# A change to a kernel

A Trainium2 kernel in Tile. Each change is traced through the code before it is run; then its result is given, and at the end why.

## The inputs

From the reference program:

~~~python
D_MODEL = 1024
BATCH = 1
SEQ = 256
DEPTH = 2
HEAD_DIM = 64
GLA_HEADS = 4
GLA_DK = 64
GLA_DV = 128
GLA_GATE_RANK = 16
GLA_GATE_NORM = 16.0
GLA_CHUNK = 64
MOBA_HEADS = 4
MOBA_BLOCK = 256
MOBA_TOPK = 3
MOBA_Q_CHUNK = 16
DSA_HEADS = 4
DSA_TOPK = 256
IDX_HEADS = 8
IDX_DIM = 64
DSA_Q_CHUNK = 64
ROPE_THETA = 500000.0
ROPE_FRACTION = 4
MIX_WIDTH = GLA_HEADS * GLA_DV + MOBA_HEADS * HEAD_DIM + DSA_HEADS * HEAD_DIM
N_EXPERTS = 16
N_GROUPS = 4
EXPERTS_PER_GROUP = N_EXPERTS // N_GROUPS
TOP_K = 2
D_FF = 512
DN_ALPHA = (2 * DEPTH) ** 0.25
DN_BETA = (8 * DEPTH) ** -0.25
LN_EPS = 1e-5
RMS_EPS = 1e-6
IN_WIDTHS = (
    GLA_HEADS * GLA_DK, GLA_HEADS * GLA_DK, GLA_HEADS * GLA_DV, GLA_GATE_RANK, GLA_HEADS * GLA_DV,
    MOBA_HEADS * HEAD_DIM, MOBA_HEADS * HEAD_DIM, MOBA_HEADS * HEAD_DIM,
    DSA_HEADS * HEAD_DIM, DSA_HEADS * HEAD_DIM, DSA_HEADS * HEAD_DIM,
    IDX_HEADS * IDX_DIM, IDX_DIM, IDX_HEADS,
)
IN_WIDTH = sum(IN_WIDTHS)
def setup_inputs(seed: int = 0) -> dict:
    key = jax.random.key(seed)
    ks = jax.random.split(key, 16)
    f32 = jnp.float32
    def normal(k, shape, scale):
        return jax.random.normal(k, shape, f32) * scale
    x = normal(ks[0], (BATCH, SEQ, D_MODEL), 1.0)
    offsets = jax.random.randint(ks[1], (BATCH, 1), 0, 4096, dtype=jnp.int32)
    positions = offsets + jnp.arange(SEQ, dtype=jnp.int32)[None, :]
    w_in = normal(ks[2], (DEPTH, D_MODEL, IN_WIDTH), D_MODEL ** -0.5)
    gla_gate_up = normal(ks[3], (DEPTH, GLA_GATE_RANK, GLA_HEADS * GLA_DK), GLA_GATE_RANK ** -0.5)
    gla_gate_bias = normal(ks[4], (DEPTH, GLA_HEADS * GLA_DK), 0.1)
    gla_norm_gain = 1.0 + normal(ks[5], (DEPTH, GLA_DV), 0.01)
    w_out = normal(ks[6], (DEPTH, MIX_WIDTH, D_MODEL), MIX_WIDTH ** -0.5 * DN_BETA)
    ln_mix_g = 1.0 + normal(ks[7], (DEPTH, D_MODEL), 0.01)
    ln_mix_b = normal(ks[8], (DEPTH, D_MODEL), 0.01)
    router_w = normal(ks[9], (D_MODEL, N_EXPERTS), D_MODEL ** -0.5)
    router_bias = normal(ks[10], (N_EXPERTS,), 0.01)
    w_expert_gate = normal(ks[11], (DEPTH, N_EXPERTS, D_MODEL, D_FF), D_MODEL ** -0.5)
    w_expert_up = normal(ks[12], (DEPTH, N_EXPERTS, D_MODEL, D_FF), D_MODEL ** -0.5)
    w_expert_down = normal(ks[13], (DEPTH, N_EXPERTS, D_FF, D_MODEL), D_FF ** -0.5 * DN_BETA)
    ln_ffn_g = 1.0 + normal(ks[14], (DEPTH, D_MODEL), 0.01)
    ln_ffn_b = normal(ks[15], (DEPTH, D_MODEL), 0.01)
    return {'x': x, 'positions': positions, 'w_in': w_in, 'gla_gate_up': gla_gate_up,
            'gla_gate_bias': gla_gate_bias, 'gla_norm_gain': gla_norm_gain, 'w_out': w_out,
            'ln_mix_g': ln_mix_g, 'ln_mix_b': ln_mix_b, 'router_w': router_w,
            'router_bias': router_bias, 'w_expert_gate': w_expert_gate,
            'w_expert_up': w_expert_up, 'w_expert_down': w_expert_down,
            'ln_ffn_g': ln_ffn_g, 'ln_ffn_b': ln_ffn_b}
def setup_inputs(seed=0):
    import zlib
    import numpy as np
    out = dict(_drawn_inputs(seed))
    spreads = {}
    factors = {'gla_norm_gain': 16.294}
    for name, (base, spread) in spreads.items():
        noise = np.random.default_rng([zlib.crc32(name.encode()), seed]).standard_normal(out[name].shape)
        drawn = base * np.exp(spread * noise) if base else spread * noise
        out[name] = __import__('jax').numpy.asarray(drawn.astype(out[name].dtype))
    for name, factor in factors.items():
        out[name] = (out[name] * factor).astype(out[name].dtype)
    return out
~~~

## The kernel

This version passes the check below. Parts that the changes do not touch are left out, as marked.

~~~python
import math
from contextlib import ExitStack
import concourse.bass as bass
import concourse.tile as tile
from concourse import mybir
from concourse._compat import with_exitstack
F32 = mybir.dt.float32
F32R = mybir.dt.float32r
BF = mybir.dt.bfloat16
I32 = mybir.dt.int32
AF = mybir.ActivationFunctionType
OP = mybir.AluOpType
AX = mybir.AxisListType
P = 128
D = 1024
KT = D // P
L = 256
NT = L // P
DEPTH = 2
IN_W = 3672
E = 16
FF = 512
CAP = 64
ALPHA = (2 * DEPTH) ** 0.25
LN_EPS = 1e-5
RMS_EPS = 1e-6
BIG = 1e30
SENT = -3e38
THETA = 500000.0
TWO_PI = 2.0 * math.pi
CHUNKS = {"I": ([(3088, 584)], (3, 3, 2), (292, 292)), "GV": ([(512, 528)], (3, 3, 2), (264, 264)),
          "GK": ([(0, 512)], (4, 4), (512,)), "S": ([(2320, 512)], (4, 4), (512,)),
          "V": ([(2064, 256), (2832, 256)], (4, 4), (512,)), "M": ([(1552, 512)], (4, 4), (512,)),
          "GG": ([(1040, 512)], (4, 4), (512,))}
ORDER = ("I", "M", "V", "GV", "S", "GK", "GG")
OUT_ORDER = (6, 4, 0, 2)
NFEED = 15
N_T1 = 6
N_T2 = 18
N_T4 = 8
N_SM = 12
N_WS = 3
N_LAST = 2
N_WARM = 8
N_WARM2 = 6
N_DVE = 768
N_P0 = 256
class Order:
    HOP = 100.0
    FAR = 170.0
    NEAR = {"PE": 0.0, "ACT": 0.0, "DVE": 125.0, "POOL": 100.0}
    SETS = {AF.Exp: 0, AF.Ln: 1, AF.Sigmoid: 2, AF.Silu: 3, AF.Sin: 4}
    def __init__(self, nc):
        self.nc = nc
        self.clk = {"PE": 0.0, "ACT": 0.0, "DVE": 0.0, "POOL": 0.0}
        self.ready = {}
        self.banks = [0.0] * 8
        self.held = {}
        self.tasks = []
        self.table = None
        self.pe = _Lane(self, nc.tensor, "PE")
        self.act = _Lane(self, nc.scalar, "ACT")
        self.dve = _Lane(self, nc.vector, "DVE")
        self.pool = _Lane(self, nc.gpsimd, "POOL")
    def when(self, aps):
        return max([self.ready[a.tensor.name][0] for a in aps if a.tensor.name in self.ready], default=0.0) + self.HOP
    def note(self, lane, cost, ins, outs):
# ... lines 68 to 79 left out
    def mark(self, name, lane):
        self.ready[name] = (self.clk[lane], lane)
    def take(self, name):
        self.banks.remove(min(self.banks))
        self.held[name] = 0.0
    def free(self, *aps):
        for a in aps:
            self.banks.append(self.held.pop(a.tensor.name))
    def due(self, want):
        if want is None:
            return 0.0
        if isinstance(want, int):
# ... lines 92 to 97 left out
        if callable(want):
            return 0.0 if want() else None
        if isinstance(want, list):
            return self.when(want)
        return self.when([want])
    def spawn(self, gen):
        t = [gen, None]
        if self._step(t):
            self.tasks.append(t)
    def _step(self, t):
        try:
            t[1] = next(t[0])
            return True
        except StopIteration:
            return False
    def poll(self):
        moved = True
        while moved:
            moved = False
            for t in list(self.tasks):
                d = self.due(t[1])
                if d is not None and d <= self.clk["PE"]:
                    if not self._step(t):
                        self.tasks.remove(t)
                    moved = True
                    break
    def run(self, backbone=None):
        b = [backbone, None]
        alive = backbone is not None
        while alive or (backbone is None and self.tasks):
            self.poll()
            if alive:
                d = self.due(b[1])
                if d is not None and d <= self.clk["PE"]:
                    alive = self._step(b)
                    continue
            dues = [self.due(t[1]) for t in self.tasks + ([b] if alive else [])]
            dues = [d for d in dues if d is not None]
            if not self.tasks and not alive:
                break
            assert dues, "nothing can go on"
            self.clk["PE"] = max(self.clk["PE"], min(dues))
class _Lane:
    def __init__(self, order, eng, lane):
        self.o, self.e, self.lane = order, eng, lane
    def cost(self, name, out, ins, kw):
        def free(a):
            n = 1
            for s in a.shape[1:]:
                n *= s
            return n
# ... lines 149 to 169 left out
        def call(*a, **kw):
            aps = [x for x in list(a) + list(kw.values()) if isinstance(x, bass.AP)]
            out = kw.get("out", a[0] if a else None)
            ins = [x for x in aps if x is not out and x is not kw.get("accum_out")]
            outs = [out] + ([kw["accum_out"]] if "accum_out" in kw else [])
            cost = self.cost(name, out, ins, kw)
            if name == "activation" and a[2] in self.o.SETS and self.o.SETS[a[2]] != self.o.table:
                self.o.table = self.o.SETS[a[2]]
                cost += 1283.0
            self.o.note(self.lane, cost, ins, outs)
            return fn(*a, **kw)
        return call
@with_exitstack
def trunk_kernel(ctx, tc, x, positions, w_in, gate_up, gate_bias, norm_gain, w_out, ln_mix_g, ln_mix_b,
                 router_w, router_bias, w_eg, w_eu, w_ed, ln_ffn_g, ln_ffn_b, out, manual=True, dbg=None):
    nc = tc.nc
    cp = ctx.enter_context(tc.tile_pool(name="cp", bufs=1))
    fp = ctx.enter_context(tc.tile_pool(name="fp", bufs=NFEED))
    wp = ctx.enter_context(tc.tile_pool(name="wp", bufs=1))
    pp = ctx.enter_context(tc.tile_pool(name="pp", bufs=8, space=bass.MemoryType.PSUM))
    ctx.enter_context(tc.manual_schedule())
    od = Order(nc)
    pe, act, dve, pool = od.pe, od.act, od.dve, od.pool
    def dram(a, off, *dims):
        return bass.AP(tensor=a.tensor, offset=a.offset + off, ap=[list(d) for d in dims])
    def bank(name="ps"):
        b = pp.tile([P, 512], F32, name=name, tag="ps")
        od.take(b.tensor.name)
        return b
    def t2(name, shape=(P, 512), dt=F32):
        return wp.tile(list(shape), dt, name=name, tag="t2", bufs=N_T2)
    def t4(name, shape, dt=F32):
        return wp.tile(list(shape), dt, name=name, tag="t4", bufs=N_T4)
    def t1(name, shape, dt=F32):
        return wp.tile(list(shape), dt, name=name, tag="t1", bufs=N_T1)
    def sm(name, n, dt=F32, parts=P):
        return wp.tile([parts, n], dt, name=name, tag="sm", bufs=N_SM)
    def hT4(name, dt):
        return t4(name, (P, 4, L), dt)
    specs = []
    def w_cols(arr, layer, rows, width, r0, nk, cols):
        o = 0
        res = []
        for c, n in cols:
            res.append(((slice(0, nk), slice(o, o + n)), dram(arr, layer * rows * width + r0 * P * width + c,
                                                              [width, P], [P * width, nk], [1, n])))
            o += n
        return res, nk, o
    def w_pair(arr, l, p, rows, width, r0, nk):
        res = []
        for i in range(2):
            res.append(((slice(i * nk, i * nk + nk), slice(0, width)),
                        dram(arr, (l * E + 2 * p + i) * rows * width + r0 * P * width,
                             [width, P], [P * width, nk], [1, width])))
        return res, 2 * nk, width
    for l in range(DEPTH):
        for key in ORDER:
            cols, groups, _ = CHUNKS[key]
            k0 = 0
            for i, nk in enumerate(groups):
                specs.append(((l, key, i), w_cols(w_in, l, D, IN_W, k0, nk, cols)))
                k0 += nk
        for k0 in OUT_ORDER:
            specs.append(((l, "O", k0), w_cols(w_out, l, D, D, k0, 2, [(0, D)])))
        for p in range(E // 2):
            for nm, arr in (("g", w_eg), ("u", w_eu)):
                for i in range(4):
                    specs.append(((l, nm, p, i), w_pair(arr, l, p, D, FF, 2 * i, 2)))
            for k in range(4):
                specs.append(((l, "d", p, k), w_pair(w_ed, l, p, FF, D, k, 1)))
    feed = {}
    issued = [0]
    extra = {(l, nm, 1, i) for l in range(DEPTH) for nm, i in (("g", 1), ("g", 3), ("u", 1), ("u", 3))}
    def more_extra(l):
        for key, (parts, nk, w) in specs:
            if key in extra and key[0] == l:
                ts = [t2("wx") for _ in range(nk)]
                for (ks, cs), src in parts:
                    for i in range(ks.start, ks.stop):
                        nc.sync.dma_start(ts[i], src[:, i - ks.start])
                feed[key] = ts
    def more(n=1):
        for _ in range(n):
            while issued[0] < len(specs) and specs[issued[0]][0] in extra:
                issued[0] += 1
            if issued[0] >= len(specs):
                return
            key, (parts, nk, w) = specs[issued[0]]
            issued[0] += 1
            t = fp.tile([P, nk, w], F32, name="wf", tag="wf")
            for (ks, cs), src in parts:
                nc.sync.dma_start(t[:, ks, cs], src)
            feed[key] = t
    def tap(name, ap):
        if dbg is not None and name in dbg:
            nc.sync.dma_start(dbg[name], ap)
    h = []
    for t in range(NT):
        z = t4("h", (P, D))
        for n in range(2):
            nc.sync.dma_start(z[:, 512 * n:512 * n + 512], dram(x, t * P * D + 512 * n, [D, P], [1, 512]))
        h.append(z)
    def lnvec(arr, l, name):
        g = t4(name, (P, D))
        nc.gpsimd.dma_start(g[0:1], dram(arr, l * D, [D, 1], [1, D]))
        nc.gpsimd.partition_broadcast(g, g[0:1])
        return g
    more(2)
    posi = cp.tile([P, NT], I32, name="posi")
    nc.scalar.dma_start(posi, dram(positions, 0, [1, P], [P, NT]))
    lnr = t1("lnr", (6 * KT + DEPTH, P))
    rw = cp.tile([P, KT, E], F32, name="rw")
    rb = cp.tile([P, E], F32, name="rb")
    gup = cp.tile([17, 256], F32, name="gup")
    def gate_weights(l):
        nc.sync.dma_start(gup[0:16], dram(gate_up, l * 16 * 256, [256, 16], [1, 256]))
        nc.sync.dma_start(gup[16:17], dram(gate_bias, l * 256, [256, 1], [1, 256]))
    for i, (arr, l) in enumerate(((ln_mix_g, 0), (ln_mix_b, 0), (ln_mix_g, 1), (ln_mix_b, 1),
                                  (ln_ffn_g, 0), (ln_ffn_b, 0))):
        nc.sync.dma_start(lnr[i * KT:(i + 1) * KT], dram(arr, l * D, [P, KT], [1, P]))
    nc.sync.dma_start(lnr[6 * KT:6 * KT + DEPTH], dram(norm_gain, 0, [P, DEPTH], [1, P]))
    more(1)
    nc.sync.dma_start(rw, dram(router_w, 0, [E, P], [P * E, KT], [1, E]))
    nc.sync.dma_start(rb, dram(router_bias, 0, [0, P], [1, E]))
    more(1)
    gate_weights(0)
    more(2)
    more(NFEED - 6)
    ones = cp.tile([P, P], F32, name="ones")
    nc.gpsimd.memset(ones, 1.0)
    ident = cp.tile([P, P], F32, name="ident")
    nc.gpsimd.affine_select(out=ident, in_=ones, pattern=[[-1, P]], compare_op=OP.is_equal, fill=0.0,
                            base=0, channel_multiplier=1)
    madd = cp.tile([P, L], F32, name="madd")
# ... lines 304 to 306 left out
    triu = cp.tile([P, P], F32, name="triu")
# ... lines 308 to 310 left out
    trium = cp.tile([P, P], I32, name="trium")
    nc.gpsimd.tensor_copy(trium, triu)
    strict = cp.tile([P, P], BF, name="strict")
# ... lines 314 to 317 left out
    ones_b = cp.tile([P, P], BF, name="ones_b")
    nc.gpsimd.tensor_copy(ones_b, ones)
    iota = cp.tile([P, CAP], F32, name="iota")
    nc.gpsimd.iota(iota, pattern=[[1, CAP]], base=0, channel_multiplier=0, allow_small_or_imprecise_dtypes=True)
    pref = cp.tile([P, E], F32, name="pref")
    nc.gpsimd.iota(pref, pattern=[[-1, E]], base=E, channel_multiplier=0, allow_small_or_imprecise_dtypes=True)
    below = cp.tile([P, 4, 4], I32, name="below")
# ... lines 325 to 328 left out
    mhalf = cp.tile([P, 8], F32, name="mhalf")
    nc.gpsimd.memset(mhalf, -0.5)
    rc = cp.tile([P, NT, 16], F32, name="rc")
    rs = cp.tile([P, NT, 2, 8], F32, name="rs")
    def trig_tables():
        def free():
            return od.clk["DVE"] <= od.clk["PE"] + 300
        yield free
        posf = sm("posf", NT)
        dve.tensor_copy(posf, posi)
        ang = sm("ang", 32)
        ang3 = ang.rearrange("p (s t j) -> p s t j", s=2, t=NT)
        for j in range(8):
            dve.tensor_scalar(ang3[:, 0, :, j], posf, THETA ** (-j / 8.0), None, op0=OP.mult)
        yield free
        turns = sm("turns", 16)
        dve.tensor_scalar(turns, ang[:, 0:16], 1.0 / TWO_PI, None, op0=OP.mult)
        turni = sm("turni", 16, I32)
        dve.tensor_copy(turni, turns)
        dve.tensor_copy(turns, turni)
        yield free
        rest = TWO_PI
        for bits in (5, 9, 10, 24):
            m, ex = math.frexp(rest)
            c = math.floor(m * 2 ** bits) / 2 ** bits * 2.0 ** ex if bits < 24 else rest
            rest -= c
            dve.scalar_tensor_tensor(ang[:, 0:16], turns, -c, ang[:, 0:16], op0=OP.mult, op1=OP.add)
        yield free
        wrap = sm("wrap", 32)
        def wrapped(a, n):
            dve.tensor_scalar(wrap[:, 0:n], a, math.pi, -TWO_PI, op0=OP.is_gt, op1=OP.mult)
            dve.tensor_add(a, a, wrap[:, 0:n])
        wrapped(ang[:, 0:16], 16)
        yield free
        dve.tensor_scalar(wrap[:, 0:16], ang[:, 0:16], -math.pi, TWO_PI, op0=OP.is_lt, op1=OP.mult)
        dve.tensor_add(ang[:, 0:16], ang[:, 0:16], wrap[:, 0:16])
        yield free
        dve.tensor_scalar(ang[:, 16:32], ang[:, 0:16], math.pi / 2, None, op0=OP.add)
        wrapped(ang[:, 16:32], 16)
        dve.tensor_scalar(ang, ang, 3.1415925, -3.1415925, op0=OP.min, op1=OP.max)
        yield ang
        trig = sm("trig", 32)
        act.activation(trig, ang, AF.Sin)
        yield trig
        trig4 = trig.rearrange("p (s t j) -> p s t j", s=2, t=NT)
        for i in range(2):
            dve.tensor_copy(rc[:, :, 8 * i:8 * i + 8], trig4[:, 1])
        dve.tensor_scalar(rs[:, :, 0], trig4[:, 0], -1.0, None, op0=OP.mult)
        dve.tensor_copy(rs[:, :, 1], trig4[:, 0])
    def mm(o, a, b, start=True, stop=True):
        pe.matmul(o, a, b, start=start, stop=stop, skip_group_check=True)
    def tr(o, i):
        pe.transpose(o, i, ident[:i.shape[0], :i.shape[0]])
    cols = cp.tile([P, 6 * KT + DEPTH], F32, name="cols")
    lnT = cols[:, 0:6 * KT].rearrange("p (l g k) -> p l g k", l=3, g=2)
    rwc = cp.tile([P, KT, E], F32, name="rwc")
    rbe = cp.tile([P, E], F32, name="rbe")
# ... lines 386 to 398 left out
        b_ = bank("rw")
# ... lines 400 to 408 left out
    def rope(y, off, nh, t):
        v = y[:, off:off + nh * 64].rearrange("p (h d) -> p h d", d=64)
        sw = bass.AP(tensor=y.tensor, offset=y.offset + off + 8, ap=[y.ap[0], [64, nh], [-8, 2], [1, 8]])
        ra = wp.tile([P, 128], F32, name="ra", tag="rp", bufs=2)[:, 0:nh * 16].rearrange("p (h j) -> p h j", h=nh)
        rb_ = wp.tile([P, 128], F32, name="rb", tag="rp", bufs=2)[:, 0:nh * 16].rearrange("p (h j) -> p h j", h=nh)
        dve.tensor_mul(ra, v[:, :, 0:16], rc[:, t, None, :].to_broadcast([P, nh, 16]))
        dve.tensor_mul(rb_.rearrange("p h (a j) -> p h a j", a=2), sw,
                       rs[:, t, None, :, :].to_broadcast([P, nh, 2, 8]))
        dve.tensor_add(v[:, :, 0:16], ra, rb_)
    def warm(n):
        b_ = bank("warm")
        for i in range(n):
            mm(b_[:, 0:L], ident, madd)
        od.free(b_)
    def split(ps, hi, lo, eng=dve, scale=None):
        if scale is not None:
            act.activation(hi, ps, AF.Copy, scale=scale)
            eng.scalar_tensor_tensor(lo, ps, scale, hi.bitcast(F32), op0=OP.mult, op1=OP.subtract)
            return
        act.activation(hi, ps, AF.Copy)
        eng.tensor_sub(lo, ps, hi.bitcast(F32))
    class Pieces:
        def __init__(self, plan, ahead):
            self.plan, self.ahead, self.made, self.i, self.j = plan, ahead, {}, 0, 0
            self.left = {}
            for key, _, _, _ in plan:
                self.left[key] = self.left.get(key, 0) + 1
# ... lines 436 to 449 left out
        def next(self):
            self.fill()
            r = self.made.pop(self.j)
            self.j += 1
            return r
    def ln_stats(z, mv, st=None):
        if st is None:
            st = sm("st", 12).rearrange("p (a b) -> p a b", a=2)
            for i in range(2):
                dve.bn_stats(st[:, i], z[:, 512 * i:512 * i + 512])
        dve.bn_aggr(mv[:, 0:2], st)
        dve.tensor_scalar(mv[:, 2:3], mv[:, 1:2], LN_EPS, None, op0=OP.add)
        pool.tensor_tensor(mv[:, 3:4], mv[:, 2:3], mhalf[:, 0:1], op=OP.pow)
    def softmax_pv(st, qkT, vt, v0, madds, mixed):
# ... lines 464 to 503 left out
        b_ = bank("pv")
# ... lines 505 to 515 left out
        yield b_
        mixed.extend(t2("mx", (P, 2, L), F32R) for _ in range(2))
        split(pv, *mixed)
        od.free(b_)
        st.add("mix%d" % v0)
    def weight_pieces(l):
        plan = []
        for key in ORDER:
            _, groups, cols = CHUNKS[key]
            for i, nk in enumerate(groups):
                plan += [((l, key, i), kk, cols[0] * j, n) for kk in range(nk) for j, n in enumerate(cols)]
        for k0 in OUT_ORDER:
            plan += [((l, "O", k0), kk, 512 * n, 512) for kk in range(2) for n in range(2)]
        return Pieces(plan, N_WS)
    def halves(l):
        return [hT4("hhi", F32R) for _ in range(2)], [hT4("hlo", F32R) for _ in range(2)]
    def split_t(l, t, z, hhi, hlo, affine):
        for kk in range(2):
# ... lines 534 to 538 left out
            yield b_
            src = b3
            if affine is not None:
                src = t2("hT", (P, 4, P))
                for k in range(4):
                    g_, c_ = (lnT[:, affine, i, 4 * kk + k:4 * kk + k + 1] for i in range(2))
                    if t == 0 or kk == 1:
                        act.activation(src[:, k], b3[:, k], AF.Identity, scale=g_, bias=c_)
                    else:
                        dve.tensor_scalar(src[:, k], b3[:, k], g_, c_, op0=OP.mult, op1=OP.add)
            split(src, hhi[kk][:, :, t * P:(t + 1) * P], hlo[kk][:, :, t * P:(t + 1) * P],
                  pool if affine is not None and t == 0 else dve)
            od.mark(f"hT{l}{t}{kk}", "POOL" if affine is not None and t == 0 else "DVE")
            od.free(b_)
    pieces = weight_pieces(0)
    hhi, hlo = halves(0)
    for t in range(NT):
        od.spawn(split_t(0, t, h[t], hhi, hlo, None))
    pieces.fill()
    od.spawn(trig_tables())
    for l in range(DEPTH):
        done = set()
        lnv = []
        def project(widths, res, groups=((0,), (1,), (2,), (3,), (4,), (5,), (6,), (7,))):
            yield 2 * len(widths)
            ps = [[bank("pj") for _ in widths] for _ in range(NT)]
            for ks in groups:
                ws = []
                for t in range(NT):
                    sl = slice(t * P, (t + 1) * P)
                    for k in ks:
                        yield f"hT{l}{t}{k // 4}"
                        ah, al = hhi[k // 4][:, k % 4, sl], hlo[k // 4][:, k % 4, sl]
                        for j, wd in enumerate(widths):
                            if t == 0:
                                ws.append(pieces.next())
                            hi, lo = ws[(k - ks[0]) * len(widths) + j]
                            o = ps[t][j][:, 0:wd]
                            mm(o, ah, hi, start=k == 0, stop=False)
                            mm(o, ah, lo, start=False, stop=False)
                            mm(o, al, hi, start=False, stop=k == KT - 1)
                            yield None
            res.extend(ps)
        smadd = []
        cmadd = [madd[:, P:], madd]
        def indexer(ps):
            qiT = t4("qiT", (P, 4, L))
            kiT = t1("kiT", (P, L))
            yqs, yks, wi = [], [], []
            for t in range(NT):
                yq = t2("yq")
                yk = wp.tile([P, P], F32, name="yk", tag="yk", bufs=2)
                w_ = sm("wi", 8)
                act.activation(yq[:, 0:292], ps[t][0][:, 0:292], AF.Copy)
                act.activation(yq[:, 292:512], ps[t][1][:, 0:220], AF.Copy)
                dve.tensor_copy(yk[:, 0:64], ps[t][1][:, 220:284])
                dve.tensor_scalar(w_, ps[t][1][:, 284:292], 8.0 ** -0.5, None, op0=OP.mult)
                od.free(*ps[t])
                yqs.append(yq)
                yks.append(yk)
                wi.append(w_)
            for t in range(NT):
                yield yqs[t]
# ... lines 602 to 607 left out
            for t in range(NT):
                tr(b_[:, t * P:(t + 1) * P], yks[t])
            act.activation(kiT, b_[:, 0:L], AF.Copy)
            od.free(b_)
            for t in range(NT):
# ... lines 613 to 616 left out
                for a in range(4):
                    tr(b3[:, a], yqs[t][:, a * P:(a + 1) * P])
                act.activation(qiT[:, :, t * P:(t + 1) * P], b3, AF.Copy)
                od.free(b_)
            yield [qiT, kiT]
# ... lines 622 to 731 left out
        def linear(bq, bk):
# ... lines 733 to 771 left out
            S = []
# ... lines 773 to 845 left out
        def values(ps):
            for t in range(NT):
                v = t2("v")
                act.activation(v, ps[t][0], AF.Copy)
                od.free(ps[t][0])
                vt.append(v)
            done.add("v")
            yield vt
        mixS, mixM, mixG = [], [], []
        def attend(key, deps, res, v0, madds, mixed):
            yield lambda: all(d in done for d in deps)
            yield [res[0]] + list(madds) + vt
            yield from softmax_pv(done, res[0], vt, v0, madds, mixed)
        def gated(ps):
            sgs = []
            for t in range(NT):
                sg = t2("sg", (P, 4, P))
                act.activation(sg, ps[t][0].rearrange("p (h n) -> p h n", h=4), AF.Silu)
                od.free(ps[t][0])
                sgs.append(sg)
            yield lambda: "og" in done
            for t in range(NT):
                yield sgs[t]
                dve.tensor_mul(og[t], og[t], sgs[t])
            mixG.extend(hT4("mxG", F32R) for _ in range(2))
            for t in range(NT):
                yield og[t]
# ... lines 873 to 877 left out
                yield b_
                split(b3, mixG[0][:, :, t * P:(t + 1) * P], mixG[1][:, :, t * P:(t + 1) * P], scale=cols[:, 6 * KT + l:6 * KT + l + 1])
                od.free(b_)
            done.add("mixG")
            act.activation(sm("warm", 1), mhalf[:, 0:1], AF.Sigmoid)
        po = []
        def out_mm(t, n, ah, al, w, first, last):
            sl = slice(t * P, (t + 1) * P)
            mm(po[t][n], ah[:, sl], w[0], start=first, stop=False)
            mm(po[t][n], ah[:, sl], w[1], start=False, stop=False)
            mm(po[t][n], al[:, sl], w[0], start=False, stop=last)
        def backbone():
            sq_, mq_ = [], []
            seen = set()
            for i, key in enumerate(ORDER):
# ... lines 893 to 895 left out
                else:
                    yield from project(CHUNKS[key][2], r, *((((0, 1, 2), (3, 4, 5), (6, 7)),) if i == 0 else ()))
                seen.add(key)
                if key == "I":
                    od.spawn(indexer(r))
# ... lines 901 to 903 left out
                elif key == "GK":
                    od.spawn(linear(*r))
                elif key == "S":
                    od.spawn(qk(r, sq_, "S"))
                elif key == "M":
                    od.spawn(qk(r, mq_, "M"))
                elif key == "V":
                    od.spawn(values(r))
                else:
                    od.spawn(gated(r))
                if key in "SV" and "S" in seen and "V" in seen:
                    od.spawn(attend("S", ("S", "sel", "v"), sq_, 256, smadd, mixS))
                if key in "MV" and "M" in seen and "V" in seen:
                    od.spawn(attend("M", ("M", "v"), mq_, 0, cmadd, mixM))
            n_done = 0
            lnv.extend((lnvec(ln_mix_g, l, "g1"), lnvec(ln_mix_b, l, "b1")))
            for k0 in OUT_ORDER:
                if k0 == 6:
                    yield lambda: "mix256" in done
                    yield mixS
                elif k0 == 4:
                    yield lambda: "mix0" in done
                    yield mixM
                else:
                    yield lambda: "mixG" in done
                    yield mixG
                if not po:
                    yield 4
                    po.extend([bank("po") for _ in range(2)] for _ in range(NT))
                    late = []
                for kk in range(2):
                    k = k0 + kk
                    if k >= 6:
                        ah, al = (m[:, k - 6] for m in mixS)
                    elif k >= 4:
                        ah, al = (m[:, k - 4] for m in mixM)
                    else:
                        ah, al = (m[:, k] for m in mixG)
                    for n in range(2):
                        w = pieces.next()
                        for t in range(NT if n_done < KT - N_LAST else 1):
                            out_mm(t, n, ah, al, w, n_done == 0, n_done == KT - 1)
                        if n_done >= KT - N_LAST:
                            late.append((n, ah, al, w, n_done == KT - 1))
                        yield None
                    n_done += 1
            od.spawn(mixed_in(0))
            for n, ah, al, w, last in late:
                out_mm(1, n, ah, al, w, False, last)
                yield None
# ... lines 954 to 956 left out
        def mixed_in(t):
            if not zT:
                zT.extend(hT4("zT", F32) for _ in range(2))
            for n in range(2):
                yield po[t][n]
                zs = h[t][:, 512 * n:512 * n + 512]
                dve.scalar_tensor_tensor(zs, zs, ALPHA, po[t][n], op0=OP.mult, op1=OP.add)
                od.free(po[t][n])
            ln_stats(h[t], mvs[t])
            dve.tensor_scalar(mvs[t][:, 4:5], mvs[t][:, 0:1], mvs[t][:, 3:4], -1.0, op0=OP.mult, op1=OP.mult)
            for kk in range(2):
# ... lines 968 to 970 left out
                for k in range(4):
                    tr(b3[:, k], h[t][:, (4 * kk + k) * P:(4 * kk + k + 1) * P])
                act.activation(zT[kk][:, :, t * P:(t + 1) * P], b3, AF.Copy)
                od.free(b_)
            yield 1
            pls[t] = bank("lg")
            for k in range(KT):
                mm(pls[t][:, 0:E], zT[k // 4][:, k % 4, t * P:(t + 1) * P], rwc[:, k],
                   start=k == 0, stop=k == KT - 1)
        od.run(backbone())
        for i in range(2):
            tap(f"mS{l}{i}", mixS[i].bitcast(F32))
            tap(f"mM{l}{i}", mixM[i].bitcast(F32))
            tap(f"mG{l}{i}", mixG[i].bitcast(F32))
        od.run()
        more_extra(l)
        g1, b1 = lnv
        lg = sm("lg", 32)
        for t in range(NT):
            dve.scalar_tensor_tensor(lg[:, t * E:(t + 1) * E], pls[t][:, 0:E], mvs[t][:, 3:4], rbe,
                                     op0=OP.mult, op1=OP.add)
            od.free(pls[t])
        sc = sm("sc", 32)
        act.activation(sc, lg, AF.Sigmoid)
        for t in range(NT):
            act.activation(h[t], h[t], AF.Identity, scale=mvs[t][:, 3:4], bias=mvs[t][:, 4:5])
        z = [t4("z", (P, D)) for _ in range(NT)]
        for t in range(NT):
            pool.tensor_mul(z[t], h[t], g1)
            pool.tensor_add(z[t], z[t], b1)
            tap(f"hm{l}{t}", z[t])
        warm(N_WARM)
        sel = sm("sel", 32)
        sel3 = sel.rearrange("p (t e) -> p t e", t=NT)
        sel4 = sel.rearrange("p (g e) -> p g e", e=4)
        dve.tensor_add(sel3, sc.rearrange("p (t e) -> p t e", t=NT), rb[:, None, :].to_broadcast([P, NT, E]))
        sums = sm("sums", 48).rearrange("p (g n) -> p g n", n=6)
        dve.tensor_add(sums[:, :, 0:2], sel4[:, :, 0:2], sel4[:, :, 2:4])
        dve.tensor_add(sums[:, :, 2:4], sel4[:, :, 0::2], sel4[:, :, 1::2])
        rev = bass.AP(tensor=sel.tensor, offset=sel.offset + 3, ap=[sel.ap[0], [4, 8], [-1, 2]])
        dve.tensor_add(sums[:, :, 4:6], sel4[:, :, 0:2], rev)
        gt, ge = (t1(nm, (P, 8, 4, 4)) for nm in ("gt", "ge"))
        xa, xj = (sel4[:, :, :, None].to_broadcast([P, 8, 4, 4]), sel4[:, :, None, :].to_broadcast([P, 8, 4, 4]))
        gs = sm("gs", 8)
        gs3 = gs.rearrange("p (t g) -> p t g", t=NT)
        dve.tensor_reduce(gs, sums, AX.X, OP.max)
        dve.tensor_tensor(gt, xj, xa, op=OP.is_gt)
        top = sm("top", 2 * NT)
        dve.tensor_reduce(top[:, 0:NT], gs3, AX.X, OP.max)
        dve.tensor_tensor(ge, xj, xa, op=OP.is_ge)
        at = sm("at", 8)
# ... lines 1022 to 1024 left out
        dve.copy_predicated(gt, below[:, None].to_broadcast([P, 8, 4, 4]), ge)
        dve.tensor_reduce(top[:, NT:], at3, AX.X, OP.max)
        rank = sm("rank", 32)
        dve.tensor_reduce(rank.rearrange("p (g e) -> p g e", e=4), gt, AX.X, OP.add)
        dve.tensor_tensor(at3, at3, top[:, NT:][:, :, None].to_broadcast([P, NT, 4]), op=OP.is_ge)
        hot = sm("hot", 32, BF)
# ... lines 1031 to 1038 left out
        pos = sm("pos", 32)
        dve.tensor_scalar(pos, hot, -1000.0, 1000.0, op0=OP.mult, op1=OP.add)
        dve.tensor_add(pos, pos, pc[:, 0:32])
        comb = sm("comb", 32)
        comb3 = comb.rearrange("p (t e) -> p t e", t=NT)
        def slots(p):
            G = t1("G", (P, NT, 2, CAP))
            for t in range(NT):
                ps_ = pos[:, t * E + 2 * p:t * E + 2 * p + 2][:, :, None].to_broadcast([P, 2, CAP])
                dve.tensor_tensor(G[:, t], iota[:, None, :].to_broadcast([P, 2, CAP]), ps_, op=OP.is_equal)
            return G
        def gather(p, G):
            xT = t4("xT", (P, KT, P))
            for kk in range(2):
                b_ = bank("xT")
                b3 = b_.rearrange("p (a n) -> p a n", a=4)
                for k in range(4):
                    for t in range(NT):
                        mm(b3[:, k], h[t][:, (4 * kk + k) * P:(4 * kk + k + 1) * P],
                           G[:, t].rearrange("p a b -> p (a b)"), start=t == 0, stop=t == NT - 1)
                for k in range(4):
                    g_, c_ = lnT[:, l, 0, 4 * kk + k:4 * kk + k + 1], lnT[:, l, 1, 4 * kk + k:4 * kk + k + 1]
                    if kk == 0:
                        act.activation(xT[:, 4 * kk + k], b3[:, k], AF.Identity, scale=g_, bias=c_)
                    else:
                        dve.tensor_scalar(xT[:, 4 * kk + k], b3[:, k], g_, c_, op0=OP.mult, op1=OP.add)
                od.free(b_)
            return xT
        def weights(p, G):
            Gw = t1("Gw", (P, NT, 2, CAP))
            for t in range(NT):
                cs_ = comb[:, t * E + 2 * p:t * E + 2 * p + 2][:, :, None].to_broadcast([P, 2, CAP])
                dve.tensor_mul(Gw[:, t], G[:, t], cs_)
            return Gw
        def by_slot(Gw):
            b_ = bank("sT")
            for t in range(NT):
                tr(b_[:, t * P:(t + 1) * P], Gw[:, t].rearrange("p a b -> p (a b)"))
            sT = t1("sT", (P, L))
            act.activation(sT, b_[:, 0:L], AF.Copy)
            od.free(b_)
            return sT
        def scatter(p, yt, sT):
            for t in range(NT):
                for n in range(2):
                    b_ = bank("sc")
                    mm(b_, sT[:, t * P:(t + 1) * P], yt[:, n])
                    zs = z[t][:, 512 * n:512 * n + 512]
                    if p == 0:
                        dve.scalar_tensor_tensor(zs, zs, ALPHA, b_,
                                                 op0=OP.mult, op1=OP.add)
                    else:
                        dve.tensor_add(zs, zs, b_)
                    od.free(b_)
        def overflow():
            with tc.If(rmax > CAP):
                hTo = [hT4("hTo", F32) for _ in range(2)]
                for t in range(NT):
                    for kk in range(2):
                        b_ = bank("tr")
                        b3 = b_.rearrange("p (a n) -> p a n", a=4)
                        for k in range(4):
                            tr(b3[:, k], h[t][:, (4 * kk + k) * P:(4 * kk + k + 1) * P])
                        for k in range(4):
                            act.activation(hTo[kk][:, k, t * P:(t + 1) * P], b3[:, k], AF.Identity,
                                           scale=lnT[:, l, 0, 4 * kk + k:4 * kk + k + 1],
                                           bias=lnT[:, l, 1, 4 * kk + k:4 * kk + k + 1])
                        od.free(b_)
                for e in range(E):
                    gu = {}
                    for nm, arr in (("g", w_eg), ("u", w_eu)):
                        for t in range(NT):
                            gu[nm, t] = bank("gu")
                        for k in range(KT):
                            w = t2("wo")
                            nc.gpsimd.dma_start(w, dram(arr, ((l * E + e) * D + k * P) * FF, [FF, P], [1, FF]))
                            for t in range(NT):
                                mm(gu[nm, t], hTo[k // 4][:, k % 4, t * P:(t + 1) * P], w,
                                   start=k == 0, stop=k == KT - 1)
                    aTs = []
                    for t in range(NT):
                        av = t2("act")
                        act.activation(av, gu["g", t], AF.Silu)
                        dve.tensor_mul(av, av, gu["u", t])
                        od.free(gu["g", t], gu["u", t])
                        b_ = bank("aT")
                        b3 = b_.rearrange("p (a n) -> p a n", a=4)
                        for f in range(4):
                            tr(b3[:, f], av[:, f * P:(f + 1) * P])
                        aT = t2("actT", (P, 4, P))
                        act.activation(aT, b3, AF.Copy)
                        od.free(b_)
                        aTs.append(aT)
                    for n in range(2):
                        py = [bank("y") for _ in range(NT)]
                        for k in range(4):
                            w = t2("wo")
                            nc.gpsimd.dma_start(w, dram(w_ed, ((l * E + e) * FF + k * P) * D + 512 * n, [D, P], [1, 512]))
                            for t in range(NT):
                                mm(py[t], aTs[t][:, k], w, start=k == 0, stop=k == 3)
                        for t in range(NT):
                            zs = z[t][:, 512 * n:512 * n + 512]
                            dve.scalar_tensor_tensor(zs, py[t], over[:, t * E + e:t * E + e + 1], zs,
                                                     op0=OP.mult, op1=OP.add)
                        od.free(*py)
        G = slots(0)
        xT = gather(0, G)
        dve.tensor_mul(comb, hot, sc)
        den = sm("den", NT)
        dve.tensor_reduce(den, comb3, AX.X, OP.add)
        dve.reciprocal(den, den)
        dve.tensor_mul(comb3, comb3, den[:, :, None].to_broadcast([P, NT, E]))
        over = sm("over", 32)
        dve.scalar_tensor_tensor(over, pos, float(CAP), comb, op0=OP.is_ge, op1=OP.mult)
        cnt = sm("cnt", 1)
        dve.tensor_reduce(cnt, pc[:, 2 * E:3 * E], AX.X, OP.max)
        od.free(pc)
        cnti = sm("cnti", 1, I32)
        dve.tensor_copy(cnti, cnt)
        late = None
        rmax = None
        for p in range(E // 2):
            gu = []
            for nm in ("g", "u"):
                b_ = bank("gu")
                for i in range(4):
                    u = feed.pop((l, nm, p, i))
                    for k in (2 * i, 2 * i + 1):
                        for e in range(2):
                            mm(b_[64 * e:64 * e + 64], xT[:, k, 64 * e:64 * e + 64], u[2 * e + k % 2] if type(u) is list else u[:, 2 * e + k % 2],
                               start=k == 0, stop=k == KT - 1)
                    if type(u) is not list:
                        more()
                gu.append(b_)
                if nm == "g":
                    av = t2("act")
                    act.activation(av, b_, AF.Silu)
                    Gw = weights(p, G)
                    if p + 1 < E // 2:
                        G = slots(p + 1)
            dve.tensor_mul(av, av, gu[1])
            od.free(*gu)
            sT = by_slot(Gw)
            if p + 1 < E // 2:
                xT = gather(p + 1, G)
            b_ = bank("aT")
            b3 = b_.rearrange("p (a n) -> p a n", a=4)
            for f in range(4):
                tr(b3[:, f], av[:, f * P:(f + 1) * P])
            aT = t2("actT", (P, 4, P))
            act.activation(aT, b3, AF.Copy)
            od.free(b_)
            if late:
                scatter(*late)
            py = [bank("y") for _ in range(2)]
            for k in range(4):
                u = feed.pop((l, "d", p, k))
                for n in range(2):
                    for e in range(2):
                        mm(py[n][64 * e:64 * e + 64], aT[:, k, 64 * e:64 * e + 64],
                           u[:, e, 512 * n:512 * n + 512], start=k == 0, stop=k == 3)
                more()
            yt = t4("yt", (P, 2, 512))
            act.activation(yt[:, 0], py[0], AF.Copy)
            dve.tensor_copy(yt[:, 1], py[1])
            od.free(*py)
            late = p, yt, sT
            if p == 6:
                overflow()
                g2, b2 = lnvec(ln_ffn_g, l, "g2"), lnvec(ln_ffn_b, l, "b2")
                if l + 1 < DEPTH:
                    gate_weights(l + 1)
            if p == 0:
                rmax = nc.values_load(cnti[0:1, 0:1], min_val=0, max_val=L)
        last = l == DEPTH - 1
        if not last:
            pieces = weight_pieces(l + 1)
            hhi, hlo = halves(l + 1)
            pieces.fill(pool)
        _, yt, sT = late
        sb = {}
        for t in range(NT):
            for n in range(2):
                sb[t, n] = bank("sc")
                mm(sb[t, n], sT[:, t * P:(t + 1) * P], yt[:, n])
        if not last:
            warm(N_WARM2)
        def close(t, z, hhi, hlo, nxt=l + 1, last=last, sb=sb, g2=g2, b2=b2):
            st = sm("st", 12).rearrange("p (a b) -> p a b", a=2)
            mv = sm("mv", 5)
            for n in range(2):
                yield sb[t, n]
                yield "DVE", 100.0
                zs = z[:, 512 * n:512 * n + 512]
                dve.tensor_add(zs, zs, sb[t, n])
                od.free(sb[t, n])
                yield "DVE", 100.0
                dve.bn_stats(st[:, n], zs)
            ln_stats(z, mv, st)
            if not last:
                yield mv
                if t == 0:
                    dve.tensor_scalar(mv[:, 4:5], mv[:, 0:1], mv[:, 3:4], -1.0, op0=OP.mult, op1=OP.mult)
                for n in range(2):
                    zs = z[:, 512 * n:512 * n + 512]
                    if t == 0:
                        act.activation(zs, zs, AF.Identity, scale=mv[:, 3:4], bias=mv[:, 4:5])
                    else:
                        dve.tensor_scalar(zs, zs, mv[:, 0:1], mv[:, 3:4], op0=OP.subtract, op1=OP.mult)
                yield from split_t(nxt, t, z, hhi, hlo, 2)
                pool.tensor_mul(z, z, g2)
                pool.tensor_add(z, z, b2)
            else:
                if t == NT - 1:
                    done.add("stats")
                yield mv
                dve.tensor_scalar(mv[:, 4:5], mv[:, 0:1], mv[:, 3:4], -1.0, op0=OP.mult, op1=OP.mult)
                if t < NT - 1:
                    act.activation(z, z, AF.Identity, scale=mv[:, 3:4], bias=mv[:, 4:5])
                for c, eng, q in (((slice(0, N_P0), pool, nc.sync), (slice(N_P0, D), dve, nc.sync)) if t < NT - 1 else
                                  ((slice(N_DVE, D), pool, nc.scalar),)):
                    if t == NT - 1:
                        act.activation(z[:, c], z[:, c], AF.Identity, scale=mv[:, 3:4], bias=mv[:, 4:5])
                    if eng is dve:
                        yield lambda: "stats" in done
                    eng.tensor_mul(z[:, c], z[:, c], g2[:, c])
                    eng.tensor_add(z[:, c], z[:, c], b2[:, c])
                    q.dma_start(dram(out, t * P * D + c.start, [D, P], [1, c.stop - c.start]), z[:, c])
                if t == NT - 1:
                    for c0 in (0, N_DVE // 2):
                        c = slice(c0, c0 + N_DVE // 2)
                        dve.scalar_tensor_tensor(z[:, c], z[:, c], mv[:, 0:1], g2[:, c], op0=OP.subtract, op1=OP.mult)
                        dve.scalar_tensor_tensor(z[:, c], z[:, c], mv[:, 3:4], b2[:, c], op0=OP.mult, op1=OP.add)
                        nc.sync.dma_start(dram(out, t * P * D + c0, [D, P], [1, N_DVE // 2]), z[:, c])
        for t in range(NT):
            od.spawn(close(t, z[t], hhi, hlo))
# ... lines 1275 to 1277 left out
_INS = ['x', 'positions', 'w_in', 'gla_gate_up', 'gla_gate_bias', 'gla_norm_gain', 'w_out', 'ln_mix_g', 'ln_mix_b',
        'router_w', 'router_bias', 'w_expert_gate', 'w_expert_up', 'w_expert_down', 'ln_ffn_g', 'ln_ffn_b']
def kernel(**inputs):
# ... lines 1281 to 1285 left out
    for name in _INS:
        a = _np.ascontiguousarray(inputs[name])
        arrays[f"in_{name}_dram"] = a
        args.append(nc.dram_tensor(f"in_{name}_dram", a.shape, mybir.dt.from_np(a.dtype), kind="ExternalInput").ap())
    args.append(nc.dram_tensor("out_0_dram", (1, L, D), F32, kind="ExternalOutput").ap())
# ... lines 1291 to 1295 left out
~~~

## The check

Each version is built for the chip and then run in the instruction-level simulator with its race detector on. The run must end, and the outputs must be finite and agree with the reference within bounds. A version can fail by a data race, a semaphore race, a deadlock, NaN or inf, wrong values, a read of memory that it has not written, or a refusal by the build. The simulator fills memory that was never written with NaN and refuses most reads of bytes that still belong to an earlier tile. Tile gives a tile its slot at its first write; tiles of one tag take their slots in the order in which the code first writes them, while other ready work may be reordered; a deadlock over slots is found when the kernel is built. The race detector takes semaphore waits and drains, with what follows from them, as order. Queue order serves between TensorE's matmuls and transposes, except in the row-tile case below; on another engine it does not order a compute instruction's write after an earlier compute instruction's read, whatever the distance. It also counts as data races, when nothing orders them, two engines on one PSUM bank and 32-partition quadrant, reads included; two matmuls from different row tiles of one tiling mode into one bank and quadrant; and two Pool instructions in which different Q7 cores both read or both write the same 16 partitions, the cores being counted from each operand's start partition. A wait on an engine's compute instruction covers its earlier compute instructions. Most reads of SBUF or PSUM bytes last written under another tensor's name are refused, padding included.

## Change 1, to the kernel above

~~~diff
--- before.py
+++ after.py
@@ -1074,15 +1074,20 @@
             b_ = bank("sT")
             for t in range(NT):
                 tr(b_[:, t * P:(t + 1) * P], Gw[:, t].rearrange("p a b -> p (a b)"))
-            sT = t1("sT", (P, L))
-            act.activation(sT, b_[:, 0:L], AF.Copy)
+            sT = t1("sT", (P, L), F32R)
+            ws = sm("ws", 1)
+            dve.tensor_scalar(sT, b_[:, 0:L], 0.0, None, op0=OP.is_gt)
+            dve.tensor_reduce(ws, b_[:, 0:L], AX.X, OP.add)
             od.free(b_)
-            return sT
+            return sT, ws
+        def place(b_, t, n, yt, sT):
+            for i in range(2):
+                mm(b_, sT[:, t * P:(t + 1) * P], yt[n][i], start=i == 0, stop=i == 1)
         def scatter(p, yt, sT):
             for t in range(NT):
                 for n in range(2):
                     b_ = bank("sc")
-                    mm(b_, sT[:, t * P:(t + 1) * P], yt[:, n])
+                    place(b_, t, n, yt, sT)
                     zs = z[t][:, 512 * n:512 * n + 512]
                     if p == 0:
                         dve.scalar_tensor_tensor(zs, zs, ALPHA, b_,
@@ -1178,7 +1183,7 @@
                         G = slots(p + 1)
             dve.tensor_mul(av, av, gu[1])
             od.free(*gu)
-            sT = by_slot(Gw)
+            sT, ws = by_slot(Gw)
             if p + 1 < E // 2:
                 xT = gather(p + 1, G)
             b_ = bank("aT")
@@ -1198,9 +1203,9 @@
                         mm(py[n][64 * e:64 * e + 64], aT[:, k, 64 * e:64 * e + 64],
                            u[:, e, 512 * n:512 * n + 512], start=k == 0, stop=k == 3)
                 more()
-            yt = t4("yt", (P, 2, 512))
-            act.activation(yt[:, 0], py[0], AF.Copy)
-            dve.tensor_copy(yt[:, 1], py[1])
+            yt = [[t2("yt", dt=F32R) for _ in range(2)] for _ in range(2)]
+            for n in range(2):
+                split(py[n], *yt[n], scale=ws)
             od.free(*py)
             late = p, yt, sT
             if p == 6:
@@ -1220,7 +1225,7 @@
         for t in range(NT):
             for n in range(2):
                 sb[t, n] = bank("sc")
-                mm(sb[t, n], sT[:, t * P:(t + 1) * P], yt[:, n])
+                place(sb[t, n], t, n, yt, sT)
         if not last:
             warm(N_WARM2)
         def close(t, z, hhi, hlo, nxt=l + 1, last=last, sb=sb, g2=g2, b2=b2):
~~~

### Trace

1. The hunks, in order.
 - `by_slot`: `sT` stays in tag t1 at (P, 256) but becomes F32R. It is written by a DVE `is_gt` instead of an ACT copy. A new `ws` of one column takes tag sm and comes from a DVE row sum of the same PSUM bank. Two values are returned.
 - `place`: new. It issues two matmuls into one bank, start at i=0 and stop at i=1.
 - `scatter`: calls `place`.
 - Pair loop: unpacks `sT, ws`.
 - `yt`: one t4 tile of (P, 2, 512) becomes four t2 tiles of (P, 512) F32R, filled by `split(..., scale=ws)`.
 - Tail: the four `sb` banks are filled through `place`.

2. Does the algebra hold? `Gw[:, t]` is [128 tokens, 2 x 64 slots]. After `tr`, the partitions are 128 slots and columns 0:256 are tokens. `gather` sums both t into the same slot columns, and a slot belongs to one token over both token tiles. The row sum is that token's weight plus zeros. The old product was weight times y; the new one is indicator times (ws times y). For an empty slot, `ws` is 0 and the indicator is 0, and y is finite because `xT` is then the affine bias. `comb` is `hot*sc` over a positive sum, and `sc` is a sigmoid, so a selected weight is above zero. A position of 64 or more matches no `iota` column in either version and is left to `over`. The values agree.

3. Is precision lost? `split` writes hi as F32R and lo as `ps*scale - hi`. The indicator, 0 or 1, is exact in F32R. Hi plus lo restores the scaled value, so this does not threaten the bounds.

4. Operands of the new DVE instructions. `dve.tensor_scalar(sT, b_[:, 0:L], 0.0, ...)` has one PSUM input and an SBUF output, and so does `tensor_reduce`. The Trainium skill's PSUM page allows VectorE one tensor input from PSUM. In `split`, the `scalar_tensor_tensor` has one PSUM tensor, one SBUF tensor and the [P,1] scalar `ws`, a form already present with `cols[...]` in `gated`. `ws` is F32, so no low-precision sum arises. `place` gives F32R to both matmul operands, each produced as F32R. Shapes are 128x128 stationary and 128x512 moving, output 512 fp32, one bank. All legal.

5. Banks. In `by_slot` both reads are DVE and follow the PE transposes by data dependence. In `split(py[n], ...)`, ACT reads bank n, then DVE reads the same bank together with `hi`, which ACT wrote. That read of `hi` orders the DVE access after ACT's. Bank n=1 is another bank. In `place`, start on the first matmul clears the bank and the second adds, both on PE over full rows. No collision appears.

6. Who writes the new names? `ws` is fully written by the reduce before `split`. `yt[n][0]` and `yt[n][1]` are written over all 512 columns before `place` reads them. `late = p, yt, sT` carries the lists, and `_, yt, sT = late` unpacks three values. No unwritten read.

7. Tag sm, 12 slots. At `ws` for p=0 the long-lived tiles are `pos`, `comb`, `over` and `cnti`. `hot`, `sc`, `den` and `cnt` have had their last reads. One `ws` at a time dies at `split`. Even with a few left-out `mvs` tiles there is room. Tag t1 has the same number of tiles as before.

8. Tag t2, 18 slots. Four new tiles are taken per pair with `N_T2` unchanged; who else holds slots? `extra` names g1, g3, u1 and u3 of pair 1. `w_pair` returns `2 * nk` = 4 rows, and `ts = [t2("wx") for _ in range(nk)]` makes 4 tiles per key: 16 tiles. `more_extra(l)` writes them before pair 0, and they are read only at p=1. Two slots remain.

9. Trip p=0, by hand. `av` is tile 17 and `aT` tile 18. The old kernel needed nothing more from t2 here, since `yt` was t4. Now `yt[0][0]` can take `av`'s slot, free after the aT transposes, and `yt[0][1]` can take `aT`'s, free after the down matmuls. `yt[1][0]` finds 16 wx plus 2 yt = 18 held. `yt[0]` is last read by `scatter(*late)` at p=1, and the first wx read is `feed.pop((l, "g", 1, 1))`, also at p=1. So the first write of `yt[1][0]` in the code stands before every instruction that could release a slot for it.

10. Could PE run on and release one? The p=1 gate matmuls need `xT`, gathered before `yt` in the code, and the g0 weights. They also need a PSUM bank, and `py` holds only two of eight. By data alone PE could reach the g1 matmuls, whose release frees four slots. This is therefore not a pure data cycle: it closes only if the blocked first write holds back later PE work. Two printed lines bear on that. `ctx.enter_context(tc.manual_schedule())` makes the code order the schedule on each engine. `rmax = nc.values_load(cnti[0:1, 0:1], ...)` stands at the end of p=0, after the blocked ACT and DVE writes and before PE's p=1 matmuls, and its register serves a `tc.If` that covers several engines. If either makes PE wait in code order, no wx slot is ever released. How far the scheduler may go past a blocked write in this mode is not printed.

11. Middle trip, p=3. No wx is left. Live t2 tiles are the late four, `av`, `aT` and the new four, at most 10. At p=7 the count is the same. In `overflow()` after p=6 the late four stay, and `wo`, `act` and `actT` fit in the remaining 14. Only p=0 of each layer is tight.

12. Tail. `sb` takes four banks with two matmuls each, all reading `yt` and `sT` of p=7 written earlier. `split_t` takes t2 `hT` tiles after them; there is room.

13. Weighing. Values, operands, PSUM order and first writes hold. The one fault candidate is the t2 demand at p=0: 16 prefetched wx tiles and four yt tiles against 18 slots, with the releasing reads later in the code than the third yt write. With the order set by hand, a slot deadlock found at the build is the likelier result. A pass needs PE to be scheduled past the blocked writes. The forecast is a deadlock, with real doubt.

Verdict before the run: it deadlocks (chance of passing: 36 in 100).

### Result

The version deadlocked.

~~~text
DeadlockException: Deadlock detected!
Tile wo_3129 (needed by I-3088, BassTileConditionalBlock from kernel.py::1099) is waiting for a slot of tag 't2' of pool 'wp' (bufs=18); only 4 of that tag's slots are held (by yt_3080, yt_3081, yt_3082, yt_3083), but this control-flow block can't start until as many are free as its body uses.
If the tiles on a line above must be live at the same time, raise bufs= for their tag or give some of them another tag.
  line 1296, in kernel: with tile.TileContext(nc) as tc:
~~~

## Trying a fix

The message places the stall at the conditional of `overflow()`, not at p=0: `yt_3080` to `yt_3083` hold 4 of 18 t2 slots, and the block waits for as many as its body uses. That body writes 16 `wo` for gate and up and 8 more for down per expert, plus `act` and `actT`, over 16 experts, so it likely claims all 18. Only 14 can be free. The change moved `yt` to t2; after p=6, `late` keeps it for `scatter(*late)` in p=7, behind the block in code order, so neither can go first. Step 11 wrongly counted 14 as enough. A repair can empty t2 before the block. Scattering pair 6 ahead of `overflow()` does so and costs no space; `yt` as two t4 tiles would need nine of eight slots there.

~~~diff
--- before.py
+++ after.py
@@ -1210,4 +1210,6 @@
             late = p, yt, sT
             if p == 6:
+                scatter(*late)
+                late = None
                 overflow()
                 g2, b2 = lnvec(ln_ffn_g, l, "g2"), lnvec(ln_ffn_b, l, "b2")
~~~

With pair 6 scattered first, its four `yt` tiles get their last reads before the conditional and all 18 t2 slots can come free. At p=7 `if late:` skips, then `late` is set again for the tail, so each pair is added once. The scatter's banks are freed before the block. The p=0 crowding was evidently passed, since no wx is held in the message. The remaining risk is a value or race fault in code the build had not reached, which looks small. Chance of passing: 86 in 100.

The patched version passed the check.

The run confirms that scattering pair 6 before `overflow()` lets the build order both layers, and that the values and the races checked hold; it was not run on a chip. The patch cures the fault for the check and keeps all of change 1. It moves pair 6's scatter from behind pair 7's gate and up matmuls to before the block. Two t4 tiles with a ninth slot are another place, which was not tried; their space is not shown.

## Why change 1 failed

As the message puts it, this control-flow block can't start until as many slots of the tag are free as its body uses, so here the four `yt` tiles, whose last reader stands behind the block and which its body does not use, count against it. The block still waited with 14 t2 slots free, so its body needs more than 14; whether it needs all 18 is not shown. Before the change `yt` lay in t4, from which the body takes only two `hTo`; with two `h`, two `z`, `xT` and `yt` they fill exactly `N_T4 = 8`.

On a chip. The build stops while the instructions are being ordered, so no program exists and nothing reaches a chip.

The trace in hindsight. The outcome was right by a wrong cause. Steps 9 and 10 decided it, at p = 0. Their sum, 16 wx plus 4 yt against 18, is correct, but the build had got past p = 0 with the wx slots released. Step 10 left open how far scheduling goes past a blocked write; that doubt is settled against the forecast cause, since the patched version takes the same slots at p = 0 and passes.

Step 11 is false where it says that "`wo`, `act` and `actT` fit in the remaining 14". Its "Only p=0 of each layer is tight" is false too: p = 6 stopped the build. Step 13, "The one fault candidate is the t2 demand at p=0", is false: the fault was at the block after p = 6.

To carry over. When a tile that stays live across a `tc.If` block, and that the block's body does not use, is moved to a tag that the body also uses, check that the slots left free by the tiles live there are at least as many as the body takes besides the live tiles that it uses, since the block waits for all of them at once. If they are fewer, move a last reader before the block or use another tag.
